# A change to a kernel

A Trainium2 kernel in raw Bass. Each change is traced through the code before it is run; then its result is given, and at the end why.

## The inputs

From the reference program:

~~~python
D_MODEL = 1024
BATCH = 1
SEQ = 256
DEPTH = 1
GDN_HEADS = 8
GDN_DK = 128
GDN_DV = 128
GDN_CONV = 4
CHUNK = 64
SC_WIDTH = D_MODEL
SC_CONV = 3
D_FF_RAW = (8 * D_MODEL + 2) // 3
D_FF = (D_FF_RAW + 255) // 256 * 256
EPS = 1e-6
N_MOD = 6
QK_W = GDN_HEADS * GDN_DK
V_W = GDN_HEADS * GDN_DV
QKV_W = 2 * QK_W + V_W
Q_OFF = 0
K_OFF = Q_OFF + QK_W
V_OFF = K_OFF + QK_W
Z_OFF = V_OFF + V_W
A_OFF = Z_OFF + V_W
BETA_OFF = A_OFF + GDN_HEADS
SCB_OFF = BETA_OFF + GDN_HEADS
SCC_OFF = SCB_OFF + SC_WIDTH
SCX_OFF = SCC_OFF + SC_WIDTH
GA_OFF = SCX_OFF + SC_WIDTH
GB_OFF = GA_OFF + D_MODEL
IN_COLS = GB_OFF + D_MODEL
DEPTH_2 = 2
N_MIXERS = 2
N_GLA = (DEPTH_2 + 1) // 2
N_MLA = DEPTH_2 // 2
GLA_HEADS = 4
GLA_DK = D_MODEL // 2 // GLA_HEADS
GLA_DV = D_MODEL // GLA_HEADS
GLA_GATE_RANK = 16
GLA_TAU = 16.0
GLA_CHUNK = 64
MLA_HEADS = 8
MLA_NOPE = 128
MLA_ROPE = 64
MLA_VDIM = 128
MLA_Q_RANK = 384
MLA_KV_RANK = 256
ROPE_THETA = 10000.0
Q_BLOCK = 128
def setup_inputs(seed=0):
    out = dict(first_inputs(seed))
    for name, value in second_inputs(seed + 1).items():
        if name != "x":
            out[name + "_2"] = value
    return out
def setup_inputs(seed=0):
    import zlib
    import numpy as np
    out = dict(_drawn_inputs(seed))
    spreads = {}
    factors = {'norm1_w': 5.473,
     'gdn_norm_w': 8.0,
     'norm2_w': 8.0,
     'norm_mix_2': 2.739,
     'norm_ffn_2': 3.241,
     'gla_g_out_2': 5.718,
     'mla_g_q_2': 8.0,
     'mla_g_kv_2': 8.0,
     'final_norm_2': 2.864}
    for name, (base, spread) in spreads.items():
        noise = np.random.default_rng([zlib.crc32(name.encode()), seed]).standard_normal(out[name].shape)
        drawn = base * np.exp(spread * noise) if base else spread * noise
        out[name] = jnp.asarray(drawn.astype(out[name].dtype))
    for name, factor in factors.items():
        out[name] = (out[name] * factor).astype(out[name].dtype)
    return out
~~~

## The kernel

This version passes the check below. Parts that the changes do not touch are left out, as marked.

~~~python
from contextlib import ExitStack
import numpy as np
import concourse.bass as bass
from concourse import mybir
F32 = mybir.dt.float32
F32R = mybir.dt.float32r
I32 = mybir.dt.int32
ALU = mybir.AluOpType
ACT = mybir.ActivationFunctionType
AX_X = mybir.AxisListType.X
P = 128
EPS = 1e-6
# ... lines 13 to 22 left out
class Stream:
# ... lines 24 to 26 left out
    def __init__(self, n, per, first, wide=1):
# ... lines 28 to 31 left out
        self.fill0, self.free = [], []
        for j, s in enumerate(self.slots):
            spans = range(s, s + wide)
            self.free.append(max(cls.slot_user.get(x, 0) for x in spans))
# ... lines 36 to 40 left out
        self.end = cls.blocks
    def landed(self, i, j):
        return 16 * self.fill0[j] + 16 * i + 16
    def done(self, i, j):
        return self.block0 + i * self.per + j + 1
class SplitStream:
# ... lines 47 to 50 left out
    def __init__(self, n, per, slots=SLOTS):
# ... lines 52 to 58 left out
        self.end = Stream.blocks
        self.free = [Stream.slot_user.get(s, 0) for s in range(slots)]
# ... lines 61 to 63 left out
        for s in range(self.RINGS):
            if s % self.SLOTS < slots:
                Stream.slot_user[s] = self.end
    def landed(self, i, j):
        return 16 * (i * (self.per // self.slots) + self.fill0[j % self.slots] + j // self.slots + 1)
    def done(self, i, j):
        return self.block0 + i * self.per + j + 1
    def piece(self, i, j):
        return self.piece0 + i * self.per + j + 1
def program(nc, a, out):
    x, c1, c2, pos = a["x"], a["c"], a["c_2"], a["positions_2"]
    SEQ, D = x.shape[1:]
    KB = D // P
# ... lines 77 to 82 left out
    FB = DFF // P
# ... lines 84 to 100 left out
    with ctx:
# ... lines 102 to 105 left out
        bank = [pairs[n // 2][:, n % 2, :] for n in range(4)]
# ... lines 107 to 109 left out
        SLOT = KB * P
        TW = T + 2
        REST = SplitStream.RINGS + 2 * KB * T // SLOT
        REST_AT = REST * SLOT + 2 * KB * (TW - T)
# ... lines 114 to 119 left out
        h1_parts = x_space[:, 0:2 * KB * T].rearrange("p (k a t) -> p k a t", k=KB, a=2)
# ... lines 121 to 179 left out
        def piece(shape):
# ... lines 181 to 186 left out
            elif len(shape) == 3:
                ap = ap.rearrange("p (a b c) -> p a b c", a=shape[0], b=shape[1])
            elif len(shape) == 4:
# ... lines 190 to 295 left out
        for at in range(SplitStream.RINGS, 2 * HALF):
            Stream.slot_user[at] = st_p.end
        st_f1, st_d1 = SplitStream(FB // 2, 4), SplitStream(KB // 2, 8)
        st_h2 = SplitStream(H2, 6, slots=3)
        for at in H1_SLOTS:
            Stream.slot_user[at] = st_h2.end
        st_o2 = Stream(1, KB, [2, 6, 10, 3, 7, 11, 16, 17])
        st_f2, st_d2 = SplitStream(FB // 2, 4), SplitStream(KB // 2, 8)
        for at in H1_SLOTS:
            Stream.slot_user[at] = st_f2.end
# ... lines 306 to 312 left out
        IN_PARTS = [range(KB)]
        OUT_PARTS = [range(0, 6), range(6, 12), range(12, 17), range(17, FB)]
        def slot(s, kb=KB, n=P):
            at = s * SLOT if s < REST else REST_AT + (s - REST) * SLOT
            return ring[:, at:at + kb * n].rearrange("p (k n) -> p k n", k=kb)
# ... lines 318 to 329 left out
        LOW_OF = {0: 0, 1: 1, 3: 2, 4: 3, 6: 4}
# ... lines 331 to 372 left out
        def _(sp):
# ... lines 374 to 380 left out
            def load_ada(u, w=None, col=None, halves=(0, 1)):
                if w is None:
# ... lines 383 to 389 left out
            def stream(st, src, extra=None, used=lambda j: j):
                for j in range(st.per):
                    if st.free[j]:
                        sp.wait_ge(S("gemm_done"), st.free[j])
# ... lines 394 to 396 left out
                with sp.Fori(1, st.n) as i:
                    for j in range(st.per):
                        sp.wait_ge(S("gemm_done"), st.done(i - 1, used(j)))
                        load_block(st, i, j, src(i, j))
            def split_stream(st, src, parts, extra=None, follows=False, between=None, until=1):
# ... lines 402 to 405 left out
                for j in range(st.per):
                    if st is st_f1 and j < st.slots:
                        if st.raw_free[j]:
                            sp.wait_ge(S("split"), st.raw_free[j])
                    elif j >= st.slots or follows:
                        sp.wait_ge(S("split"), st.piece(0, j) - st.slots)
                    elif st.free[j]:
                        sp.wait_ge(S("gemm_done"), st.free[j])
# ... lines 414 to 429 left out
            def ffn_stream(st_f, st_d, w_in, w_out, extra_f=None, extra_d=None, until=1):
                wf, wd = kview(w_in), kview(w_out)
                split_stream(st_f, lambda i, j: wf[:, :, bass.ds(i * 2 * P + (j // 2) * P + (j % 2) * DFF, P)], IN_PARTS, extra_f, until=until)
                split_stream(st_d, lambda i, j: wd[:, OUT_PARTS[j % 4].start:OUT_PARTS[j % 4].stop, bass.ds(i * 2 * P + j // 4 * P, P)],
                             OUT_PARTS, extra_d, follows=True, until=st_d.n if extra_d else 1)
# ... lines 435 to 444 left out
            def load_all(st, w, js=range(KB)):
                for j in js:
                    if st.free[j]:
                        sp.wait_ge(S("gemm_done"), st.free[j])
# ... lines 449 to 465 left out
            def ada1(i, j):
# ... lines 467 to 469 left out
                elif j == 4:
# ... lines 471 to 478 left out
            ffn_stream(st_f1, st_d1, a["w_ffn_in"][0], a["w_ffn_out"][0], *ada_units(A_FFN1, 5, 3), until=st_f1.n)
# ... lines 480 to 483 left out
            def ada4(i, j):
# ... lines 485 to 487 left out
                elif j == 2:
                    load_ada(A_GLA + 1)
            split_stream(st_h2, lambda i, j: wg[:, :, bass.ds(i * (P * head_cols2[j][1]) + head_cols2[j][0], P)], IN_PARTS, ada4, follows=True, until=H2)
# ... lines 491 to 493 left out
            sp.wait_ge(S("gemm_done"), st_lat.free[0])
# ... lines 495 to 589 left out
        def _(pe):
# ... lines 591 to 644 left out
            def split_product(st, i, j, acc, x_parts, ks, kb, ready=None, part=None):
                x_high, x_low = x_parts if isinstance(x_parts, tuple) else (x_parts[:, :, 0, :], x_parts[:, :, 1, :])
                hi, lo = (w[:, j % st.slots, :].rearrange("p (k n) -> p k n", n=P) for w in (w_high, w_low))
                for n, k in enumerate(ks):
                    if part is not None and k not in part:
                        continue
                    if n == 0:
                        pe.wait_ge(S("split"), st.piece(i, j))
                    if ready:
                        pe.wait_ge(S(ready[0]), ready[1] + k + 1)
                    cols = acc[:, 0:x_high.shape[-1]]
                    pe.matmul(cols, hi[:, n, :], x_high[:, k, :], start=k == 0, stop=False)
                    pe.matmul(cols, hi[:, n, :], x_low[:, k, :], start=False, stop=False)
                    mm = pe.matmul(cols, lo[:, n, :], x_high[:, k, :], start=False, stop=k == kb - 1)
                    if n == len(ks) - 1:
                        mm.then_inc(S("gemm_done"), 1)
            def ffn(n, st_f, st_d, mac, n_up, n_down, lone=False):
                m = FFN_OF[n]
                parts_made = LOW_OF[n] * KB
                def hidden(i, unit=None, up4=False):
                    first = isinstance(i, int) and i == 0
                    for j in range(4):
                        if j % 2 == 0:
                            pe.wait_ge(S("evacuated"), st_f.done(i, j + 1) + 3 - 4)
                        elif first:
# ... lines 670 to 672 left out
                        split_product(st_f, i, j, HIDDEN[j // 2][:, j % 2, :], xs_parts, IN_PARTS[0], KB, ready=("h_low", parts_made) if j == 0 else None)
                        if first and j == 0:
                            norm_sum(n, range(KB - 2 if n == 1 else 3, KB))
                        if unit is not None and j == 2:
# ... lines 677 to 698 left out
                pe.wait_ge(S("evacuated"), st_d.block0 + 3 - 2)
                def output(i, last=False, down4=False):
                    for j in range(8):
# ... lines 702 to 704 left out
                        if j % 4 == 0:
                            if last and j and n != 6:
                                norm_sum(n + 1, range(KB - 2))
                            pe.wait_ge(S("evacuated"), st_d.done(i, j) + 3 - 5)
                        split_product(st_d, i, j, DOWN[j // 4], act_parts, OUT_PARTS[j % 4], FB, ready=("act_low", m * FB) if j < 4 else None)
# ... lines 710 to 713 left out
                with pe.Fori(0, st_d.n - 1) as i:
                    output(i)
                output(st_d.n - 1, last=True, down4=n_down > 0)
# ... lines 717 to 782 left out
            def head1(i, gemm, chain):
                at, step = [0], [0]
                def some(n):
                    for _ in range(n):
                        j, k = divmod(at[0], KB)
                        if gemm:
                            if k == 0:
                                pe.wait_ge(S("evacuated"), st_h1.done(i, j) + 3 - 3)
                            split_product(st_h1, i, j, bank[j % 3], h1_parts, IN_PARTS[0], KB, part=[k],
                                          ready=None if chain or j else ("h_low", 0))
                        elif j < KB:
                            if k == 0:
                                pe.wait_ge(S("short"), 7 * H1)
                                pe.wait_ge(S("evacuated"), st_p.done(0, j) + 3 - 3)
                            split_product(st_p, 0, j, bank[j % 3], (y_high, y_low), IN_PARTS[0], KB, part=[k])
                        at[0] += 1
                def products():
                    some(SPREAD1[step[0]])
                    step[0] += 1
# ... lines 802 to 811 left out
                products()
# ... lines 813 to 817 left out
                products()
# ... lines 819 to 822 left out
                products()
# ... lines 824 to 827 left out
                products()
# ... lines 829 to 832 left out
                products()
# ... lines 834 to 837 left out
                for l in range(1, LEVELS):
                    products()
# ... lines 840 to 843 left out
                    products()
# ... lines 845 to 852 left out
                products()
# ... lines 854 to 861 left out
                for c in range(NCH):
                    t, r = c // 2, slice(c % 2 * CHUNK, c % 2 * CHUNK + CHUNK)
                    cols = slice(c * CHUNK, (c + 1) * CHUNK)
                    if c:
                        products()
# ... lines 867 to 873 left out
                    if c < NCH - 1:
                        products()
# ... lines 876 to 881 left out
                products()
# ... lines 883 to 892 left out
            pe.wait_ge(S("evacuated"), st_p.done(0, PA - 1) + 3)
            pe.wait_ge(S("part_low"), 2)
            for j in range(2):
                split_product(st_p, 0, PA + j, bank[j], h1_parts, IN_PARTS[0], KB, part=range(H1 - 1))
            pe.wait_ge(S("mod_ready"), 3)
            pe.wait_ge(S("part_low"), 3)
            for j in range(KB):
                pe.wait_ge(S("evacuated"), st_p.done(0, PA + j) + 3 - 2)
                split_product(st_p, 0, PA + j, bank[j % 2], h1_parts, IN_PARTS[0], KB, part=[H1 - 1] if j < 2 else None)
            for j in range(KB):
                if j == KB - 1:
                    norm_sum(1, range(KB - 2))
                pe.wait_ge(S("evacuated"), st_p.done(0, O1 + j) + 3 - 2)
                split_product(st_p, 0, O1 + j, bank[j % 2], h_parts, IN_PARTS[0], KB, ready=("part_low", 3) if j == 0 else None)
            ffn(1, st_f1, st_d1, MAC_FFN1, 5, 3)
# ... lines 908 to 916 left out
                mm.then_inc(S("gates_done"), 1)
            def gate_channels():
                pe.wait_ge(S("gate_act"), 1)
                for h in range(H2):
                    mm = pe.matmul(bank[4 + h // 2][:, h % 2 * T:(h % 2 + 1) * T], wgate[0:RANK, h * DK2:(h + 1) * DK2], glr[0:RANK, :],
                                   start=True, stop=True)
                mm.then_inc(S("gates_done"), 1)
            def head2(i, gemm, chain):
                at = [0]
                def products(n):
                    for _ in range(n):
                        if gemm:
                            j, k = divmod(at[0], KB)
                            if k == 0:
                                pe.wait_ge(S("evacuated"), st_h2.done(i, j) + 3 - 3)
                            split_product(st_h2, i, j, bank[j % 3], h1_parts, IN_PARTS[0], KB, part=[k],
                                          ready=None if chain or j else ("h_low", LOW_OF[3] * KB))
                        else:
                            if at[0] == 0:
                                pe.wait_ge(S("head2_out"), H2 - 2)
                                pe.wait_ge(S("evacuated"), st_h2.end + 3)
                            if at[0] == 6 * (KB - 2 * DV2):
                                pe.wait_ge(S("head2_out"), H2 - 1)
                            if at[0] == 6 * (KB - DV2):
                                pe.wait_ge(S("mod_ready"), 5)
                            if at[0] < len(out_order):
                                j, k = out_order[at[0]]
                                out_part(st_o2, OUT2, j, k, big)
                        at[0] += 1
                early, late = range(KB - 2 * DV2), range(KB - 2 * DV2, KB - DV2)
                out_order = [(j, k) for ks in (early, late) for j in range(6) for k in ks] + [(j, k) for j in (6, 7) for k in range(KB - DV2)]
                def rows2(step):
                    if i < 3 and step >= 2:
# ... lines 950 to 960 stand in the diff
                n = i
                tok = [slice(t * P, (t + 1) * P) for t in range(NT)]
                products(G2)
                rows2(0)
                pe.wait_ge(S("evacuated"), st_h2.done(i - 1, 3) + 3)
                for q in range(4):
                    mm = pe.matmul(bank[3][:, (q % 2 * 2 + q // 2) * P:(q % 2 * 2 + q // 2 + 1) * P], qkv2[:, 2 + q // 2, tok[q % 2]], ident[:, :],
                                   start=True, stop=True, is_transpose=True)
                mm.then_inc(S("v2_turned"), 1)
                products(G2)
                rows2(1)
                pe.wait_ge(S("scaled2"), 15 * (n - 1) + 1)
                for t in range(NT):
                    mm = pe.matmul(bank[4][:, tok[t]], kd[:, tok[t]], ident[:, :], start=True, stop=True, is_transpose=True)
                mm.then_inc(S("kd_turned"), 1)
                products(G2)
                rows2(2)
                pe.wait_ge(S("tok2"), 4 * n)
                for c in range(2):
                    if c == 1:
                        pe.wait_ge(S("kv_done"), 3 * (n - 1) + 1)
                    pe.matmul(bank[6][:, c * T:(c + 1) * T], kd_tok[:, c, :], v_tok[:, 0, :], start=True, stop=True).then_inc(S("kv_done"), 1)
                pe.wait_ge(S("scaled2"), 15 * n)
                for t in range(NT):
                    for l in range(LEVELS):
                        pe.matmul(bank[3 + t][:, l * CHUNK:(l + 1) * CHUNK], kt[:, l, tok[t]], qt[:, l, t, :], start=True, stop=True)
                        if t * LEVELS + l < NT * LEVELS - 1:
                            products(1 if (t * LEVELS + l) % 3 < 2 else 0)
                    mm = pe.matmul(bank[3 + t][:, 2 * T - 1:2 * T], qk2[:, tok[t]], ones[:, 0:1], start=True, stop=True)
                    if t == 0:
                        pe.wait_ge(S("state2"), 3 * (n - 1) + 2)
                        pe.matmul(bank[6][:, 0:T], kd_tok[:, 2, :], v_tok[:, 1, :], start=True, stop=True).then_inc(S("kv_done"), 1)
                mm.then_inc(S("att_done"), 1)
                rows2(3)
                if not gemm:
                    ada_sum(MAC_FFN2)
                products(G2)
                rows2(4)
# ... lines 999 to 1008 left out
                products(6 * KB - at[0])
                rows2(5)
# ... lines 1011 to 1014 left out
            pe.wait_ge(S("evacuated"), st_h2.block0 + 3)
# ... lines 1016 to 1162 left out
        def _(act):
# ... lines 1164 to 1176 left out
            def copy_out(st, i, j, dst, nacc, func=ACT.Copy, scale=1.0, bank_of=None):
                act.wait_ge(S("gemm_done"), st.done(i, j))
# ... lines 1179 to 1182 left out
            def high(st, i, j, parts, free=None):
                m, s = len(parts[j % len(parts)]) * P, j % st.slots
                act.wait_ge(S(f"landed{s}"), st.landed(i, j))
                if free is not None:
                    act.wait_ge(S("gemm_done"), free)
                elif st is not st_h1 or not (isinstance(i, int) and i == 0 and j < st.slots):
                    act.wait_ge(S("gemm_done"), st.done(i, j) - st.slots)
                act.activation(w_high[:, s, 0:m], w_raw[:, s, 0:m], ACT.Copy).then_inc(S("rounded"), 1)
# ... lines 1191 to 1207 left out
            for j in range(3):
                high(st_h1, 0, j, IN_PARTS)
            act.wait_ge(S("mod_ready"), 2)
            for f in range(KB):
                act.wait_ge(S("h_scaled"), f + 2)
                act.activation(h1_parts[:, f, 0, :], hT[:, f, :], ACT.Identity, bias=mod[:, f:f + 1]).then_inc(S("h_ready"), 1)
            for f in range(KB):
                act.wait_ge(S("h_low"), f + 1)
                act.activation(hT[:, f, :], hT[:, f, :], ACT.Identity, bias=mod[:, f:f + 1]).then_inc(S("h_shifted"), 1)
            dests = ([qkv_pad[:, b, PAD:PAD + T] for b in range(3)] + [None, scb, scc, scx_pad[:, TAPS2 - 1:TAPS2 - 1 + T]])
            def part(tile, i):
                return tile[:, i, :] if isinstance(i, int) else tile[:, bass.ds(i, 1), :]
            def copy_out1(i, j, last=False):
# ... lines 1221 to 1225 left out
                elif j == 3:
                    dst = part(oall, i)
                elif j < 7:
# ... lines 1229 to 1231 left out
                else:
                    dst = part(gates, i + (j - 7) * KB)
                copy_out(st_h1, i, j, dst, 3)
                if j < 6:
                    high(st_h1, i, j + 3, IN_PARTS)
                elif not last:
                    high(st_h1, i + 1, j - 6, IN_PARTS)
                else:
                    high(st_p, 0, j - 6, IN_PARTS)
            def activate(i):
# ... lines 1242 to 1245 left out
                act.wait_ge(S("evacuated"), st_h1.done(i, 3) + 3)
                act.wait_ge(S("conv"), 12 * i + 12)
                act.activation(act3, conv, ACT.Silu).then_inc(S("silu"), 1)
                act.activation(part(oall, i), part(oall, i), ACT.Silu).then_inc(S("silu"), 1)
# ... lines 1250 to 1278 left out
            def head1(i, gemm, last=False):
                at = [0]
                def copies(step):
                    while at[0] < 9 and ready_step[at[0]] <= step:
                        j = at[0]
                        if gemm:
                            copy_out1(i, j, last)
                        elif j < KB:
                            copy_out(st_p, 0, j, hT[:, j, :], 3)
                            high(st_p, 0, j + 3, IN_PARTS)
                        at[0] += 1
# ... lines 1290 to 1308 left out
                for l in range(1, LEVELS):
# ... lines 1310 to 1312 left out
                    if not gemm and l == 2:
                        act.wait_ge(S("gemm_done"), st_h1.end)
                        act.wait_ge(S("head_out"), H1 - 1)
                        act.activation(h1_parts[:, 0:H1 - 1, 0, :], oall[:, 0:H1 - 1, :], ACT.Copy).then_inc(S("part_high"), 1)
# ... lines 1317 to 1354 left out
            def out_pairs(st, accs, base, gate, n, shift_sec):
                for j in range(KB - 1):
                    act.wait_ge(S("o_added"), base + j + 1)
                    act.wait_ge(S("gemm_done"), st.done(0, j | 1))
# ... lines 1359 to 1365 left out
            for j in range(KB):
# ... lines 1367 to 1370 left out
                high(st_p, 0, PA + j + 3, IN_PARTS)
            mix_high(KB - 1)
            for j in range(KB - 1):
# ... lines 1374 to 1377 left out
                if O1 + j + 3 < st_p.per:
                    high(st_p, 0, O1 + j + 3, IN_PARTS)
                else:
                    high(st_f1, 0, O1 + j + 3 - st_p.per, IN_PARTS, free=st_p.done(0, O1 + j))
            for f in (KB - 2, KB - 1):
                x_high(1, f, 3)
            def ffn(n, st_f, st_d, shift_sec):
                high(st_f, 0, 2, IN_PARTS, free=st_f.block0)
# ... lines 1386 to 1388 left out
                def hidden(i, last=False):
                    for q in range(2):
                        if q == 0:
                            high(st_f, i, 3, IN_PARTS)
                        elif not last:
                            high(st_f, i + 1, 1, IN_PARTS)
                        else:
                            high(st_d, 0, 1, OUT_PARTS)
                        if not last:
                            high(st_f, i + 1, 2 * q, IN_PARTS)
                        else:
                            high(st_d, 0, 2 * q, OUT_PARTS)
                        gate = evac_wide[:, 2 * q, :]
                        act.wait_ge(S("evacuated"), st_f.done(i, 2 * q + 1) + 3)
                        act.activation(gate[:, 0:T], gate[:, 0:T], ACT.Silu, bias=gate[:, T:T + 1]).then_inc(S("silu"), 1)
                        dst = act_parts[:, 2 * i + q, 0, :] if last else act_parts[:, bass.ds(2 * i + q, 1), 0, :]
                        act.wait_ge(S("ffn_act"), first + 2 * i + q + 1)
                        act.activation(dst, gate[:, 0:T], ACT.Copy).then_inc(S("act_high"), 1)
                with act.Fori(0, st_f.n - 1) as i:
                    hidden(i)
                hidden(st_f.n - 1, last=True)
                def output(i, last=False):
                    for j in range(8):
                        if j % 4 == 3:
                            b = j // 4
                            act.wait_ge(S("d_added"), FFN_OF[n] * KB + 2 * i + b + 1)
                            act.wait_ge(S("gemm_done"), st_d.done(i, j))
                            if last and b:
                                continue
                            col = (shift_sec + 2) * KB + 2 * i + b
                            scale = mod[:, col:col + 1] if last else mod[:, bass.ds(2 * i + ((shift_sec + 2) * KB + b), 1)]
                            act.activation(evac[:, b, :], DOWN[b][:, 0:T], ACT.Copy, scale=scale).then_inc(S("evacuated"), 4)
                        if last and n == 6 and j in (1, 2):
                            for f in range(3 * j - 3, 3 * j):
                                last_scale(f)
                        if j < 5:
# ... lines 1425 to 1442 stand in the diff
                act.activation(h1_parts[:, f, 0, :], hT[:, f, :], ACT.Identity, bias=mod[:, 8 * KB + f:8 * KB + f + 1]).then_inc(S("h_ready"), 1)
            for f in range(KB):
                act.wait_ge(S("h_low"), LOW_OF[3] * KB + f + 1)
                act.activation(hT[:, f, :], hT[:, f, :], ACT.Identity, bias=mod[:, 8 * KB + f:8 * KB + f + 1]).then_inc(S("h_shifted"), 1)
            def copy_out2(i, j, last=False):
                first = isinstance(i, int) and i == 0
                if j < 2:
                    dst = big[:, 2 * i + j, :] if isinstance(i, int) else big[:, bass.ds(2 * i + j, 1), :]
                else:
                    if not first:
                        if j < 4:
                            act.wait_ge(S("v2_turned"), i)
                        else:
                            act.wait_ge(S("scaled2"), 15 * i)
                    dst = qkv2[:, {2: 2, 3: 3, 4: 0, 5: 1}[j], :]
                copy_out(st_h2, i, j, dst, 3, scale=float(DK2) ** -0.5 if j == 4 else 1.0)
                if j < 3:
                    high(st_h2, i, j + 3, IN_PARTS)
                elif not last:
                    high(st_h2, i + 1, j - 3, IN_PARTS)
            copy_out2(0, 0)
            act.wait_ge(S("gates_done"), 3)
            act.activation(glr[0:RANK, :], bank[3][0:RANK, 0:T], ACT.Copy).then_inc(S("gate_act"), 1)
            copy_out2(0, 1)
            act.wait_ge(S("gates_done"), 4)
            for h in range(H2):
                act.activation(gb[:, h, :], bank[4 + h // 2][:, h % 2 * T:(h % 2 + 1) * T], ACT.Identity, bias=vec_cols[:, V_BG + h:V_BG + h + 1])\
                   .then_inc(S("gate_act"), 1)
            act.wait_ge(S("gate_act"), 1 + H2)
            act.activation(gl_a, gb, ACT.Abs).then_inc(S("gate_act"), 1)
            act.wait_ge(S("gate_act"), H2 + 2)
            act.activation(gl_a, gl_a, ACT.Exp, scale=-1.0).then_inc(S("gate_act"), 1)
            act.wait_ge(S("gate_act"), H2 + 3)
# ... lines 1476 to 1479 left out
            def head2(i, gemm, chain, last=False):
                at = [0]
                def copies(step):
                    while gemm and at[0] < 6 and ready_step2[at[0]] <= step:
                        copy_out2(i, at[0], last)
                        at[0] += 1
                if not chain:
                    at[0] = 2
# ... lines 1488 to 1499 left out
                act.wait_ge(S("evacuated"), st_h2.done(i - 1, 1) + 3)
# ... lines 1501 to 1505 left out
                if not gemm:
                    high(st_f2, 0, 0, IN_PARTS, free=st_h2.end)
# ... lines 1508 to 1520 left out
            high(st_f2, 0, 1, IN_PARTS, free=st_h2.end)
# ... lines 1522 to 1525 left out
            def latent_square(q, t):
                if q and t == NT - 1:
                    act.wait_ge(S("gemm_done"), st_lat.end)
# ... lines 1529 to 1566 left out
            def copy_queries(i):
                act.wait_ge(S("gemm_done"), st_h3.done(i, 0))
                act.activation(q_raw.rearrange("p t e f -> p (t e f)"), bank[4][:, T:2 * T], ACT.Copy).then_inc(S("q_raw"), 1)
                for e in range(2):
                    act.wait_ge(S("gemm_done"), st_h3.done(i, 1 + e))
                    act.activation(qkT[:, e].rearrange("p a t -> p (a t)"), bank[e][:, :], ACT.Copy).then_inc(S("evacuated"), 1)
            def copy_values(i):
                act.wait_ge(S("gemm_done"), st_h3.done(i, 3))
# ... lines 1575 to 1610 left out
            for j in range(2):
                high(st_f3, 0, j, IN_PARTS, free=st_d2.end)
# ... lines 1613 to 1626 left out
        def _(dve):
# ... lines 1628 to 1632 left out
            def ada_unit(u, c0, mac, ks, acc=ada_acc[:, :], sums=None):
                for k in ks:
# ... lines 1635 to 1638 left out
                    if k == 0:
                        if sums is not None:
# ... lines 1641 to 1657 left out
            def low(st, i, j, parts):
                m, s = len(parts[j % len(parts)]) * P, j % st.slots
                dve.wait_ge(S("rounded"), st.piece(i, j))
                dve.tensor_tensor(w_low[:, s, 0:m], w_raw[:, s, 0:m], w_high[:, s, 0:m].bitcast(F32), ALU.subtract)\
                   .then_inc(S("split"), 1)
# ... lines 1663 to 1671 left out
            def x_low(n, f, shift_sec):
# ... lines 1673 to 1677 left out
                dve.scalar_tensor_tensor(xs_parts[:, f, 1, 0:T], xT[:, f, :], nscale[:, f:f + 1], xs_parts[:, f, 0, 0:T].bitcast(F32),
                                         ALU.mult, ALU.subtract).then_inc(S("h_low"), 1)
            def h_low(n, f, parts):
                col = NORMS[n][1] - KB + f
                dve.wait_ge(S("h_ready"), KB * n + f + 1)
                dve.scalar_tensor_tensor(parts[:, f, 1, :], hT[:, f, :], mod[:, col:col + 1], parts[:, f, 0, :].bitcast(F32), ALU.add, ALU.subtract)\
                   .then_inc(S("h_low"), 1)
# ... lines 1685 to 1698 left out
            low(st_h1, 0, 0, IN_PARTS)
# ... lines 1700 to 1702 left out
            for f in range(KB):
                dve.scalar_tensor_tensor(hT[:, f, :], xT[:, f, :], nscale[:, f:f + 1], rstd, ALU.mult, ALU.mult).then_inc(S("h_scaled"), 1)
                if f:
                    h_low(0, f - 1, h1_parts)
            h_low(0, KB - 1, h1_parts)
            for j in (1, 2):
                low(st_h1, 0, j, IN_PARTS)
            dve.wait_ge(S("rows_landed"), 16 * n_table_dmas)
            dve.tensor_copy(pos_f[:, :], pos_i[:, :]).then_inc(S("pos"), 1)
            for j in range(3, 6):
                low(st_h1, 0, j, IN_PARTS)
            def angles():
# ... lines 1715 to 1723 left out
                for dst, src, scalar, op0, in1, op1 in (
# ... lines 1725 to 1729 left out
                    if in1 is None:
                        ins = dve.tensor_scalar(dst[:, :, :], src[:, :, :], scalar, None, op0)
                    elif isinstance(in1, float):
# ... lines 1733 to 1759 left out
            def part(tile, i):
                return tile[:, i, :] if isinstance(i, int) else tile[:, bass.ds(i, 1), :]
            def short_conv(i):
                n = i
                dve.wait_ge(S("evacuated"), st_h1.done(i, 5) + 3)
# ... lines 1765 to 1774 left out
                dve.tensor_tensor(part(y_high, i), scv, scb, ALU.mult).then_inc(S("short"), 1)
                dve.tensor_tensor(scv, scv, scb, ALU.mult).then_inc(S("short"), 1)
                dve.wait_ge(S("short"), 7 * n + TAPS2 + 3)
                dve.tensor_tensor(part(y_low, i), scv, part(y_high, i).bitcast(F32), ALU.subtract).then_inc(S("short"), 1)
            def convolve(i, k):
                if k == 0:
                    dve.wait_ge(S("evacuated"), st_h1.done(i, 2) + 3)
# ... lines 1782 to 1791 left out
            for j in range(6, 9):
                low(st_h1, 0, j, IN_PARTS)
# ... lines 1794 to 1807 left out
            low(st_h1, 1, 0, IN_PARTS)
            short_conv(0)
            low(st_h1, 1, 1, IN_PARTS)
            def decay_rows(c):
                dve.tensor_copy(hcur, part(hv, c)).then_inc(S("hcur"), 1)
                dve.wait_ge(S("hcur"), c + 1)
            def head1(i, gemm, last=False, acc=0):
                n = i
                c = i - 1
                def low1(j):
                    if gemm:
                        low(st_h1, i, j, IN_PARTS)
                    else:
                        low(st_p, 0, j, IN_PARTS)
# ... lines 1822 to 1860 left out
                for l in range(1, LEVELS):
# ... lines 1862 to 1870 left out
                    elif gemm and not last:
                        low(st_h1, i + 1, 0, IN_PARTS)
                    else:
                        low(st_p, 0, 0 if gemm else 9, IN_PARTS)
                    if not gemm and l in (3, 4):
                        at = slice(0, 4) if l == 3 else slice(4, H1 - 1)
                        dve.wait_ge(S("part_high"), 1)
                        dve.tensor_tensor(h1_parts[:, at, 1, :], oall[:, at, :], h1_parts[:, at, 0, :].bitcast(F32), ALU.subtract)\
# ... lines 1879 to 1900 left out
                if gemm and not last:
                    low(st_h1, i + 1, 1, IN_PARTS)
                else:
                    low(st_p, 0, 1 if gemm else 10, IN_PARTS)
# ... lines 1905 to 1908 left out
                if not gemm:
                    dve.tensor_tensor(h1_parts[:, c, 0, :], part(oall, c), onrm, ALU.mult).then_inc(S("part_high"), 1)
                dve.tensor_tensor(part(oall, c), part(oall, c), onrm, ALU.mult).then_inc(S("head_out"), 1)
                if not gemm:
                    dve.wait_ge(S("part_high"), 2)
                    dve.wait_ge(S("head_out"), H1)
                    dve.tensor_tensor(h1_parts[:, c, 1, :], part(oall, c), h1_parts[:, c, 0, :].bitcast(F32), ALU.subtract)\
# ... lines 1916 to 1923 left out
            dve.wait_ge(S("evacuated"), st_p.done(0, PA - 1) + 3)
# ... lines 1925 to 1929 left out
            for j in range(KB):
                dve.wait_ge(S("evacuated"), st_p.done(0, PA + j) + 3)
# ... lines 1932 to 1938 left out
                low(st_p, 0, PA + j + 3, IN_PARTS)
# ... lines 1940 to 1943 left out
            def add_blocks():
                norm_cols_scaled(1, *norm_cols(1))
                for f in range(KB):
                    if f < KB - 1:
                        dve.wait_ge(S("evacuated"), st_p.done(0, O1 + f) + 3)
                        dve.tensor_tensor(xT[:, f, :], xT[:, f, :], evac[:, f % 4, :], ALU.add).then_inc(S("o_added"), 1)
                    else:
                        dve.wait_ge(S("gemm_done"), st_p.done(0, O1 + f))
                        dve.scalar_tensor_tensor(xT[:, f, :], bank[f % 2][:, 0:T], mod[:, 2 * KB + f:2 * KB + f + 1], xT[:, f, :], ALU.mult, ALU.add)\
                           .then_inc(S("o_added"), 1)
                    dve.wait_ge(S("o_added"), 4 + f + 1)
                    if f == KB - 1:
                        dve.sem_inc(S("evacuated"), 1)
                    if f:
                        x_low(1, f - 1, 3)
                    if O1 + f + 3 < st_p.per:
                        low(st_p, 0, O1 + f + 3, IN_PARTS)
                    elif f < KB - 1:
                        low(st_f1, 0, O1 + f + 3 - st_p.per, IN_PARTS)
                x_low(1, KB - 1, 3)
            def add_down(st, first, gate, units=None):
                def blocks(i, last=False):
                    for j in range(8):
                        if units and last and j == 6:
                            ada_bias(units.sums + units.lone, units.lone, 8 - units.lone, units.first + units.lone + MOD_UNIT)
                        if j % 4 == 3:
                            b = j // 4
                            f = slice(2 * i + b, 2 * i + b + 1) if last else bass.ds(2 * i + b, 1)
                            if last and b:
                                col = gate + KB - 1
                                dve.wait_ge(S("gemm_done"), st.done(i, j))
                                dve.scalar_tensor_tensor(xT[:, KB - 1, :], DOWN[b][:, 0:T], mod[:, col:col + 1], xT[:, KB - 1, :], ALU.mult, ALU.add)\
                                   .then_inc(S("d_added"), 1)
                            else:
                                dve.wait_ge(S("evacuated"), st.done(i, j) + 3)
                                dve.tensor_tensor(xT[:, f, :], xT[:, f, :], evac[:, b, :], ALU.add).then_inc(S("d_added"), 1)
                            dve.wait_ge(S("d_added"), first + 2 * i + b + 1)
                            if last and b:
                                dve.sem_inc(S("evacuated"), 4)
                            dve.tensor_tensor(sq[:, f, :], xT[:, f, :], xT[:, f, :], ALU.mult).then_inc(S("norm_sq"), 1)
                        if j < 5:
# ... lines 1985 to 1990 stand in the diff
                            ada_copy(units.sums + units.lone, units.accs + 2, "ada_rows")
                with dve.Fori(0, st.n - 1) as i:
                    blocks(i)
                blocks(st.n - 1, last=True)
            def add_pairs(st, accs, first, gate, n, shift_sec):
                for j in range(KB):
                    if j < KB - 1:
                        dve.wait_ge(S("evacuated"), st.done(0, j) + 3)
                        dve.tensor_tensor(xT[:, j, :], xT[:, j, :], evac[:, j % 4, :], ALU.add).then_inc(S("o_added"), 1)
                    else:
                        col = gate * KB + j
                        dve.wait_ge(S("gemm_done"), st.done(0, j))
                        dve.wait_ge(S("evacuated"), st.done(0, j - 1) + 3)
                        dve.scalar_tensor_tensor(xT[:, j, :], accs[j // 2][:, j % 2 * T:(j % 2 + 1) * T], mod[:, col:col + 1], xT[:, j, :],
                                                 ALU.mult, ALU.add).then_inc(S("o_added"), 1)
                    dve.wait_ge(S("o_added"), first + j + 1)
                    if j == KB - 1:
                        dve.sem_inc(S("evacuated"), 1)
                    if j:
                        x_low(n, j - 1, shift_sec)
                x_low(n, KB - 1, shift_sec)
            class Units:
                def __init__(self, first, up, down, c_first, mac, sums, accs=0, lone=0):
                    self.lone = lone
                    self.first, self.up, self.down, self.c_first, self.mac, self.sums, self.accs = first, up, down, c_first, mac, sums, accs
                def some(self, n, ks, acc=None):
                    c0 = 0 if isinstance(n, int) and n < self.c_first else KB
                    if self.down:
                        if acc is None:
                            acc = acc4[:, n, :] if n < 4 else ada_acc[:, :]
                        if ks[0] == 0 and self.lone and isinstance(n, int) and n == 1:
                            self.bias(0)
                        if ks[0] == 0 and not isinstance(n, int):
# ... lines 2024 to 2031 left out
            def ffn(n, st_f, st_d, units):
                low(st_f, 0, 2, IN_PARTS)
# ... lines 2034 to 2036 left out
                def hidden(i, last=False, unit=None, half=0):
                    for q in range(2):
                        if q == 0:
                            low(st_f, i, 3, IN_PARTS)
                        elif not last:
                            low(st_f, i + 1, 1, IN_PARTS)
                        else:
                            low(st_d, 0, 1, OUT_PARTS)
                        both = evac_wide[:, 2 * q:2 * q + 2, :]
                        prod, up = evac[:, 2 * q, :], evac_wide[:, 2 * q + 1, :]
                        dve.wait_ge(S("gemm_done"), st_f.done(i, 2 * q + 1))
                        scale = rstd_wide[:, :].rearrange("p (a t) -> p a t", a=1).broadcast_to([P, 2, TW])
                        dve.tensor_tensor(both, HIDDEN[q][:, :, 0:TW], scale, ALU.mult).then_inc(S("evacuated"), 2)
                        if not last:
                            low(st_f, i + 1, 2 * q, IN_PARTS)
                        else:
                            low(st_d, 0, 2 * q, OUT_PARTS)
                        dve.wait_ge(S("silu"), 2 * H1 + first + 2 * i + q + 1)
                        dve.scalar_tensor_tensor(prod, up[:, 0:T], up[:, T:T + 1], prod, ALU.add, ALU.mult).then_inc(S("ffn_act"), 1)
                        if last and q == 0 and not units.down:
                            units.bias(units.up - 1)
                        if unit is not None:
                            units.some(unit, [4 * half + 2 * q, 4 * half + 2 * q + 1])
                        dve.wait_ge(S("act_high"), first + 2 * i + q + 1)
                        f = slice(2 * i + q, 2 * i + q + 1) if last else bass.ds(2 * i + q, 1)
                        dve.tensor_tensor(act_parts[:, f, 1, :], prod, act_parts[:, f, 0, :].bitcast(F32), ALU.subtract).then_inc(S("act_low"), 1)
                for i in range(2 * units.up):
                    hidden(i, unit=i // 2, half=i % 2)
                if 2 * units.up < st_f.n - 1:
                    with dve.Fori(2 * units.up, st_f.n - 1) as i:
                        hidden(i)
                hidden(st_f.n - 1, last=True)
                dve.wait_ge(S("evacuated"), st_f.end + 3)
                dve.sem_inc(S("h_scaled"), KB)
# ... lines 2071 to 2077 stand in the diff
                dve.wait_ge(S("norm_sq"), 3 * KB + f + 1)
                dve.tensor_scalar(xT[:, f, :], xT[:, f, :], mod[:, 6 * KB + f:6 * KB + f + 1], None, ALU.add).then_inc(S("h_ready"), 1)
            dve.wait_ge(S("h_ready"), 3 * KB)
            norm_scale(3, *norm_cols(3))
            for f in range(KB):
                dve.scalar_tensor_tensor(hT[:, f, :], xT[:, f, :], nscale[:, f:f + 1], rstd, ALU.mult, ALU.mult).then_inc(S("h_scaled"), 1)
# ... lines 2084 to 2091 stand in the diff
            dve.memset(kt, 0.0).then_inc(S("segment"), 1)
            dve.memset(kd_tok, 0.0).then_inc(S("segment"), 1)
            for l in range(LEVELS):
                b = 1 << l
                dve.tensor_copy(halves_c[:, l, :].rearrange("p (n b) -> p n b", b=b), halves[:, l, :].rearrange("p (n h b) -> p n h b", h=2, b=b)[:, :, 1, :])\
                   .then_inc(S("segment"), 1)
            low(st_h2, 0, 4, IN_PARTS)
            dve.wait_ge(S("gate_act"), H2 + 4)
            dve.scalar_tensor_tensor(gl_m, gb, 0.0, gl_a, ALU.min, ALU.subtract).then_inc(S("gate_log"), 1)
            dve.wait_ge(S("gate_log"), 1)
            dve.wait_ge(S("segment"), 4 + LEVELS)
            dve.tensor_tensor_scan(gb.rearrange("p h t -> p (h t)"), segment, gl_m.rearrange("p h t -> p (h t)"), 0.0, ALU.mult, ALU.add)\
               .then_inc(S("gate_log"), 1)
            dve.wait_ge(S("gate_log"), 2)
            low(st_h2, 0, 5, IN_PARTS)
            for j in range(3):
                low(st_h2, 1, j, IN_PARTS)
            cum = expo[:, 7 * T:8 * T]
            def decays(n):
                c = n - 1
                dve.tensor_copy(cum, part(gb, c)).then_inc(S("expo"), 1)
                dve.wait_ge(S("expo"), 14 * c + 1)
                for l in range(LEVELS):
                    b = 1 << l
                    v = cum.rearrange("p (n h b) -> p n h b", h=2, b=b)
                    ref = v[:, :, 0, b - 1:b].broadcast_to([P, T // (2 * b), b])
                    e = expo[:, l * T:(l + 1) * T].rearrange("p (h n b) -> p h n b", h=2, b=b)
                    dve.tensor_tensor(e[:, 0], ref, v[:, :, 0, :], ALU.subtract).then_inc(S("expo"), 1)
                    dve.tensor_tensor(e[:, 1], v[:, :, 1, :], ref, ALU.subtract).then_inc(S("expo"), 1)
                v = cum.rearrange("p (n k) -> p n k", k=CHUNK)
                dve.tensor_tensor(expo[:, 6 * T:7 * T].rearrange("p (n k) -> p n k", k=CHUNK), v[:, :, CHUNK - 1:CHUNK].broadcast_to([P, NCH, CHUNK]), v,
                                  ALU.subtract).then_inc(S("expo"), 1)
            def head2(i, gemm=True, last=False):
                n, c = i, i - 1
                dve.wait_ge(S("evacuated"), st_h2.done(c, 5) + 3)
# ... lines 2127 to 2139 left out
                if gemm:
                    low(st_h2, i, 3, IN_PARTS)
                    low(st_h2, i, 4, IN_PARTS)
# ... lines 2143 to 2166 left out
                if gemm:
                    low(st_h2, i, 5, IN_PARTS)
                if not gemm:
                    ada_bias(SUM_GLA, 0, A_FFN2 - A_GLA, A_GLA + MOD_UNIT)
                if gemm and not last:
                    low(st_h2, i + 1, 0, IN_PARTS)
                    low(st_h2, i + 1, 1, IN_PARTS)
# ... lines 2174 to 2176 left out
                if not gemm:
                    low(st_f2, 0, 0, IN_PARTS)
# ... lines 2179 to 2186 left out
                if gemm and not last:
                    low(st_h2, i + 1, 2, IN_PARTS)
# ... lines 2189 to 2194 left out
            low(st_f2, 0, 1, IN_PARTS)
# ... lines 2196 to 2253 left out
            for j in range(2):
                low(st_f3, 0, j, IN_PARTS)
# ... lines 2256 to 2275 left out
~~~

## The check

Each version is built for the chip and then run in the instruction-level simulator with its race detector on. The run must end, and the outputs must be finite and agree with the reference within bounds. A version can fail by a data race, a semaphore race, a deadlock, NaN or inf, wrong values, a read of memory that it has not written, or a refusal by the build. The simulator fills memory that was never written with NaN and refuses most reads of bytes that still belong to an earlier tile. The race detector takes semaphore waits and drains, with what follows from them, as order. Queue order serves between TensorE's matmuls and transposes, except in the row-tile case below; on another engine it does not order a compute instruction's write after an earlier compute instruction's read, whatever the distance. It also counts as data races, when nothing orders them, two engines on one PSUM bank and 32-partition quadrant, reads included; two matmuls from different row tiles of one tiling mode into one bank and quadrant; and two Pool instructions in which different Q7 cores both read or both write the same 16 partitions, the cores being counted from each operand's start partition. A wait on an engine's compute instruction covers its earlier compute instructions. Most reads of SBUF or PSUM bytes last written under another tensor's name are refused, padding included.

## Change 1, to the kernel above

~~~diff
--- before.py
+++ after.py
@@ -950,11 +950,16 @@
                         row = 2 * i + step // 2
                         ada_rows(A_GLA + row, KB, row, step % 2)
                 if not chain:
-                    products(KB)
+                    for k in range(KB):
+                        for j in range(3):
+                            split_product(st_h2, i, j, bank[j], h1_parts, IN_PARTS[0], KB, part=[k], ready=None if j else ("h_low", LOW_OF[3] * KB))
+                    at[0] = 3 * KB
                     low_rank()
+                    rows2(2)
                     products(KB)
                     gate_channels()
-                    for step in range(2, 6):
+                    rows2(3)
+                    for step in range(4, 6):
                         products(KB)
                         rows2(step)
                     return
@@ -1425,18 +1430,17 @@
                             high(st_d, i, j + 3, OUT_PARTS)
                         elif not last:
                             high(st_d, i + 1, j - 5, OUT_PARTS)
+                        elif n == 1:
+                            high(st_h2, 0, j - 5, IN_PARTS, free=st_d.done(i, j - 1))
                 act.preload_act_table_set(LOG_EXP)
                 with act.Fori(0, st_d.n - 1) as i:
                     output(i)
                 output(st_d.n - 1, last=True)
             ffn(1, st_f1, st_d1, 3)
-            high(st_h2, 0, 0, IN_PARTS)
             norm(2)
             for f in range(KB):
                 act.wait_ge(S("h_scaled"), 2 * KB + f + 2)
                 act.activation(sq[:, f, :], xT[:, f, :], ACT.Square, bias=mod[:, 6 * KB + f:6 * KB + f + 1]).then_inc(S("norm_sq"), 1)
-            for j in (1, 2):
-                high(st_h2, 0, j, IN_PARTS)
             norm(3)
             for f in range(KB):
                 act.wait_ge(S("h_scaled"), 3 * KB + f + 2)
@@ -1985,6 +1989,8 @@
                             low(st, i, j + 3, OUT_PARTS)
                         elif not last:
                             low(st, i + 1, j - 5, OUT_PARTS)
+                        elif st is st_d1:
+                            low(st_h2, 0, j - 5, IN_PARTS)
                         if units and not last:
                             units.some(units.up + i, [j], acc4[:, bass.ds(i, 1), :])
                         if units and last and j == 4:
@@ -2071,7 +2077,6 @@
                 add_down(st_d, 2 + FFN_OF[n] * KB, {1: 5, 4: 13, 6: 19}[n] * KB, units if units.down else None)
             add_blocks()
             ffn(1, st_f1, st_d1, Units(A_FFN1, 5, 3, 4, MAC_FFN1, SUM_FFN1, ACC_HEAD))
-            low(st_h2, 0, 0, IN_PARTS)
             norm_scale(2, *norm_cols(2))
             norm_apply(2, xT)
             for f in range(KB):
@@ -2084,8 +2089,7 @@
                 if f:
                     h_low(3, f - 1, h1_parts)
             h_low(3, KB - 1, h1_parts)
-            for j in (1, 2, 3):
-                low(st_h2, 0, j, IN_PARTS)
+            low(st_h2, 0, 3, IN_PARTS)
             dve.memset(segment, 1.0).then_inc(S("segment"), 1)
             dve.wait_ge(S("segment"), 1)
             dve.memset(segment.rearrange("p (c k) -> p c k", k=CHUNK)[:, :, 0:1], 0.0).then_inc(S("segment"), 1)
~~~

### Trace

1. The hunks, in order.
- PE `head2`, `if not chain` branch: `products(KB)` becomes a k-outer, j-inner loop of `split_product(st_h2, i, j, bank[j], ...)` over banks 0 to 2, with `at[0] = 3 * KB`. `rows2(2)` and `rows2(3)` move earlier, and the closing loop covers steps 4 and 5. It touches `split`, `h_low` and `gemm_done`.
- ACT `ffn.output`: for `last`, j >= 5 and n == 1 it adds `high(st_h2, 0, j - 5, IN_PARTS, free=st_d.done(i, j - 1))`. It touches `w_high` slots 0 to 2 and `rounded`. The standalone `high(st_h2, 0, 0)` and the loop over (1, 2) are removed.
- DVE `add_down.blocks`: for `last`, j >= 5 and `st is st_d1` it adds `low(st_h2, 0, j - 5, IN_PARTS)`, touching `w_low` slots and `split`.
- DVE: `low(st_h2, 0, 0)` after `ffn(1, ...)` is removed, and the loop (1, 2, 3) shrinks to `low(st_h2, 0, 3)`.

2. PE hunk, banks. The old `products` waited at k == 0 on `evacuated >= st_h2.done(i, j) + 3 - 3`, which for i = 0 is block0+1, block0+2 and block0+3 for j = 0, 1, 2. The new loop has no such wait. Is some earlier evacuation left uncovered? The line `pe.wait_ge(S("evacuated"), st_h2.block0 + 3)` stands after `head2`'s definition, before its calls, and equals the largest of the three. The banks are covered.

3. PE hunk, ordering within the loop. Each j at k = 0 waits on `split >= st_h2.piece(0, j)`. For j = 0 each k also waits on `h_low`, and j = 1, 2 follow in the same queue. `start=k == 0` opens one group in each of three different banks, so no zero region is shared between open groups. `gemm_done` rises at k = 7 for j = 0, 1, 2 in that order, which agrees with `done(0, j)`. `at[0] = 24` makes the next product j = 3, k = 0. The first pass therefore needs pieces 0, 1 and 2 split, where formerly piece 0 was enough. The next steps must show who produces them.

4. PE hunk, `rows2`. Steps 2 to 5 are each still called once, in ascending order. The body of `low_rank` and part of the `ada` code are left out, so nothing more is claimed about bank 3 or the row accumulators.

5. ACT hunk, `w_high` reuse. `st_d1` has 8 pieces per trip on 4 slots. In the last trip slot 0 holds j = 4, slot 1 holds j = 5, slot 2 holds j = 6 and slot 3 holds j = 7. `st_h2` has three slots. Piece 0 to slot 0 waits on `st_d.done(i, 4)`, piece 1 to slot 1 on `done(i, 5)`, and piece 2 to slot 2 on `done(i, 6)`. Each names the last matmul reader of its slot, so the `free` values are right.

6. `w_raw` refill. The SP queue with `follows=True` waits on `split >= st_h2.piece(0, j) - 3`. With D the count after all `st_d1` pieces, that is D-2, D-1 and D. The last users of raw slots 0, 1, 2 are pieces D-3, D-2 and D-1, whose `low` has then finished. `low` for D itself is issued at j = 4 of the last trip, before any new `low`. No cycle arises on this side in the printed lines.

7. The last ACT trip by hand, n = 1, `last=True`.
- j = 0, 1, 2: `high(st_d, i, 3)`, then 4, then 5.
- j = 3: b = 0, so `last and b` is false. The copy to `evac` runs, then `high(st_d, i, 6)`.
- j = 4: `high(st_d, i, 7)`.
- j = 5: the new branch gives `high(st_h2, 0, 0)`.
- j = 6: `high(st_h2, 0, 1)`.
- j = 7: `j % 4 == 3` holds and b = 1. After the waits on `d_added` and `gemm_done` comes `if last and b:` / `continue`.

8. Does that `continue` reach the new line? The innermost loop is `for j in range(8)`, and the `if j < 5` chain with its new `elif n == 1` arm stands later in the same body. The `continue` skips it. In the old code nothing was due at j = 7 of the last trip, so the skip cost nothing. Now `high(st_h2, 0, 2)` is never emitted, and its other call, the loop over (1, 2), is removed. ACT emits two of the three pieces.

9. The DVE counterpart. `blocks` has no `continue`. At j = 7 with `last`, it issues the `scalar_tensor_tensor` into `xT`, waits on `d_added`, increments `evacuated` by 4, writes `sq`, and then reaches `low(st_h2, 0, 2, IN_PARTS)`. That begins with `dve.wait_ge(S("rounded"), st.piece(i, j))`, which is D+3. ACT has raised `rounded` to D+2 only.

10. Can a later increment meet D+3? The next printed `high` is in `copy_out2(0, 0)`, as `high(st_h2, 0, 3)`. ACT reaches it only after the norm 2 and norm 3 loops. The norm 3 loop has `act.wait_ge(S("h_scaled"), 3 * KB + f + 2)`, and the eight increments that feed it come from the DVE line `dve.scalar_tensor_tensor(hT[:, f, :], ...).then_inc(S("h_scaled"), 1)`, which follows the stuck `low` in DVE order. `copy_out2` also waits on `gemm_done` for `st_h2`, whose j = 0 product needs `h_low`, raised by `h_low(3, ...)` on DVE behind the same block.

11. Both sides are then fixed. DVE waits for `rounded` = D+3, ACT waits for `h_scaled`, and PE waits for `h_low` in the new loop. The SP loads do not raise `rounded`. The bodies of `norm`, `norm_scale` and `norm_apply` are left out, but `piece` counts one `high` per piece throughout the passing code, so no spare `rounded` increment is available without upsetting every later threshold.

12. Remaining place: `low(st_h2, 0, 3)` alone after norm 3 would keep piece order 0, 1, 2, 3 had piece 2 been rounded. It adds no fault of its own.

13. Weighing. The slot reuse, the bank evacuation and the accumulation groups all close. The missing third `high` does not depend on timing. The DVE queue stops at the end of the first FFN's down projection on every schedule, before PE's new loop can finish or any output is written. No race or wrong value shows in the printed lines before that point. The forecast is a deadlock.

Verdict before the run: it deadlocks (chance of passing: 3 in 100).

### Result

The version deadlocked.

~~~text
DeadlockException: Deadlock detected!
simulate(): machine quiescent with 46 timeline(s) still parked — deadlock:
  core 0 I-12508: parked on SemWait { wait: SyncWait { sync_type: semaphore, id: 209, ant_name: Some("rounded"), wait_mode: sem_ge_imm, wait_value: Some(175), wait_reg: None }, receive_overhead_ns: 7 }
  core 0 I-14052: parked on SemWait { wait: SyncWait { sync_type: semaphore, id: 96, ant_name: Some("barrier_Pool_Activation_PE_DVE_SP_gather"), wait_mode: sem_ge_imm, wait_value: Some(4), wait_reg: None }, receive_overhead_ns: 8 }
  core 0 I-450: parked on SemWait { wait: SyncWait { sync_type: semaphore, id: 110, ant_name: Some("split"), wait_mode: sem_ge_imm, wait_value: Some(175), wait_reg: None }, receive_overhead_ns: 0 }
  core 0 I-5312: parked on SemWait { wait: SyncWait { sync_type: semaphore, id: 135, ant_name: Some("norm_sq"), wait_mode: sem_ge_imm, wait_value: Some(25), wait_reg: None }, receive_overhead_ns: 29 }
[cut]
~~~

## Trying a fix

Steps 8 and 9 found it. The first park, `rounded` at 175, is DVE's D+3 in `low(st_h2, 0, 2, ...)`; ACT's `continue` at j = 7 skips the matching `high`. The printed message is cut.

~~~diff
--- before.py
+++ after.py
@@ -1420,4 +1420,6 @@
                             act.wait_ge(S("gemm_done"), st_d.done(i, j))
                             if last and b:
+                                if n == 1:
+                                    high(st_h2, 0, j - 5, IN_PARTS, free=st_d.done(i, j - 1))
                                 continue
                             col = (shift_sec + 2) * KB + 2 * i + b
~~~

ACT now rounds piece 2 after the last down product, so `rounded` reaches 175 and DVE goes on to the norms. Its slot is free, since `done(i, 7)` follows `done(i, 6)`. The `d_added` and `gemm_done` waits before it do not need piece 2. The risk is a second fault behind the deadlock: `rows2(2)` and `rows2(3)` now run earlier, and their accumulators and `low_rank` are left out. Passing is more likely than not. Chance of passing: 80 in 100.

The patched version passed the check.

The run confirms that the skipped `high` was the only fault the check finds; the patched version was not run on a chip. The patch cures it and keeps the whole change. The new call stands behind the waits for `d_added` and `st_d.done(i, 7)`, though slot 2 needs only `done(i, 6)`. No run tested the `head2` hunk alone. DVE's `blocks` has no `continue` to mend.

## Why change 1 failed

The deciding rule comes from the code: each piece that `low` waits for needs its own `rounded` increment from a `high`. The kernel before the change has the same `continue`, but its separate `high` calls after the loop protected it. A chip would hang too: the Trainium skill's "Debugging Trainium Hangs" lists unsatisfiable semaphore waits.

The trace in hindsight. The forecast was right. Step 8 decided it, and step 9 supplied the waiting side. Step 11's "PE waits for `h_low`" in the new loop does not fit the message, which shows a `norm_sq` wait at 25 = 3·8 + 1, likely PE's sum for norm 3, ahead of that loop. What step 10 says of the norm 3 loop holds, but ACT likely never gets that far. The count of 25 in `norm_sq` would come from its first `ACT.Square` in the norm 2 loop, so it stops inside `norm(2)` or at that loop's `h_scaled` wait for 2·8 + 0 + 2 = 18. D is 172: 72 for `st_h1`, 24 for `st_p`, 44 for `st_f1` and 32 for `st_d1`. Step 2 places the `block0 + 3` wait before calls of `head2` that are not printed, and step 4 leaves `low_rank` open. The patched version passed, which settles both doubts, and the slot reuse of steps 5 and 6, for the simulator only.

To carry over. When paired per-piece calls on two engines are moved into the tail of an existing loop, run its last trip on each engine and check that no `continue` or branch skips the increment for which the other engine waits.
